# A change to a kernel

A Trainium2 kernel in Tile. Each change is traced through the code before it is run; then its result is given, and at the end why.

## The inputs

From the reference program:

~~~python
D_MODEL = 2048
BATCH = 1
SEQ = 256
DEPTH = 1
N_META = 16
D_MIX = 2 * D_MODEL
D_CONV = D_MIX // 2
CONV_GROUPS = 16
SHORT_CONV_W = 3
D_SSM = D_MIX - D_CONV
SSM_HEAD_DIM = 64
SSM_HEADS = D_SSM // SSM_HEAD_DIM
SSM_GROUPS = 8
SSM_HEADS_PER_GROUP = SSM_HEADS // SSM_GROUPS
SSM_STATE = 128
SSM_CONV_W = 4
CHUNK = 128
SSD_FRONT_PAD = CHUNK - N_META
D_XBC = D_SSM + 2 * SSM_GROUPS * SSM_STATE
D_IN_PROJ = 3 * D_CONV + D_SSM + D_XBC + SSM_HEADS
D_FF = 4 * D_MODEL
EPS = 1e-6
DT_MIN = 1e-3
DT_MAX = 1e-1
kernel_name = "hymba_shortconv_ssd_hybrid_layer"
_first_inputs = setup_inputs
_narrow_inputs = setup_inputs
~~~

The reference program's inputs, by name, type and shape:

~~~text
x: float32 [1, 256, 2048]
meta_tokens: float32 [16, 2048]
w_in: float32 [1, 2048, 12320]
short_conv_w: float32 [1, 3, 2048]
conv_norm_g: float32 [1, 2048]
ssm_conv_w: float32 [1, 4, 4096]
ssm_conv_b: float32 [1, 4096]
dt_bias: float32 [1, 32]
a_log: float32 [1, 32]
d_skip: float32 [1, 32]
ssm_norm_g: float32 [1, 2048]
w_out: float32 [1, 4096, 2048]
pre_mix_g: float32 [1, 2048]
post_mix_g: float32 [1, 2048]
pre_mlp_g: float32 [1, 2048]
post_mlp_g: float32 [1, 2048]
w_ff1: float32 [1, 2048, 8192]
w_ff2: float32 [1, 8192, 2048]
~~~

## The kernel

This version passes the check below.

~~~python
from contextlib import ExitStack
import numpy as np
import concourse.bass as bass
import concourse.tile as tile
from concourse import mybir
from concourse._compat import with_exitstack
F32 = mybir.dt.float32
F32R = mybir.dt.float32r
BF16 = mybir.dt.bfloat16
AF = mybir.ActivationFunctionType
ALU = mybir.AluOpType
AX = mybir.AxisListType
P = 128
D = 2048
SEQ = 256
META = 16
T = SEQ + META
KD = D // P
DFF = 4 * D
NFF = DFF // P
NCONV = 16
NGRP = 8
EPS = 1e-6
NFINE = 3
O_B, O_C, O_V, O_Z, O_X = 0, 2048, 4096, 6144, 8192
O_SB, O_SC, O_DT = 10240, 11264, 12288
V_G0, V_G2, V_GCN, V_GSN, V_SCW, V_CW, V_CB, V_DSK, V_DTB, V_AL = (
    0, 16, 32, 48, 64, 112, 240, 272, 288, 289)
NV = 290
C_ID, C_MASK, C_REP, C_SEL, C_M4, C_OZ, C_HOT, C_NS = (
    0, 128, 256, 384, 392, 396, 397, 403)
NCST = 787
def bc(ap, axis, shape):
    return ap.unsqueeze(axis).broadcast_to(shape)
@with_exitstack
def hymba_layer(ctx: ExitStack, tc: tile.TileContext, ht, x, meta, vec, cst, g1, g3,
                w_in, w_out, w_ff1, w_ff2, out):
    nc = tc.nc
    PSUM = bass.MemoryType.PSUM
    mm = nc.tensor.matmul
    tr = nc.tensor.transpose
    stt = nc.vector.scalar_tensor_tensor
    ts = nc.vector.tensor_scalar
    mul = nc.vector.tensor_mul
    act = nc.scalar.activation
    const = ctx.enter_context(tc.tile_pool(name="const", bufs=1))
    ring = ctx.enter_context(tc.tile_pool(name="ring", bufs=3))
    yctx = ctx.enter_context(ExitStack())
    nrm = yctx.enter_context(tc.tile_pool(name="nrm", bufs=1, side="right"))
    pm = ctx.enter_context(tc.tile_pool(name="pm", bufs=4, space=PSUM))
    pa = ctx.enter_context(tc.tile_pool(name="pa", bufs=3, space=PSUM))
    pn = ctx.enter_context(tc.tile_pool(name="pn", bufs=1, space=PSUM))
    def banks(i):
        if i % 2 == 0:
            return [pm.tile([P, 512], F32, tag="mm", name="mm") for _ in range(4)]
        return ([pa.tile([P, 512], F32, tag="aux", name="mm") for _ in range(3)]
                + [pn.tile([P, 512], F32, tag="n", name="mm")])
    def auxbank():
        return pa.tile([P, 512], F32, tag="aux", name="aux")
    def rsqrt(r, v, t):
        act(t, v, AF.Sqrt)
        nc.vector.reciprocal(r, t)
        stt(t, r, -0.5, v, op0=ALU.mult, op1=ALU.mult)
        mul(t, t, r)
        stt(r, t, 1.5, r, op0=ALU.add, op1=ALU.mult)
    aux, clock = [], [0]
    def later(delay, fn):
        aux.append((clock[0] + delay, fn))
    def chain(steps):
        if steps:
            (delay, fn), rest = steps[0], steps[1:]
            def run():
                fn()
                chain(rest)
            later(delay, run)
    def pump():
        clock[0] += 1
        due = [a for a in aux if a[0] <= clock[0]]
        if due:
            first = min(due, key=lambda a: a[0])
            aux.remove(first)
            first[1]()
    def drain():
        while aux:
            pump()
    def kp(w, k0, nk, c0, n):
        return w[k0 * P:(k0 + nk) * P, c0:c0 + n].rearrange("(k p) n -> p k n", p=P)
    groups = []
    for q in range(4):
        conv, ssm = [("c", q), ("v", q), ("b", q)], [("s", 2 * q), ("s", 2 * q + 1)]
        groups += [("z", q)] + (conv + ssm if q == 0 else ssm + conv)
    pieces = []
    for kind, i in groups:
        for j in range(4):
            if kind == "s":
                segs = [(0, O_X + 256 * i, 256), (256, O_SB + P * i, P), (384, O_SC + P * i, P)]
            else:
                base = {"z": O_Z, "c": O_C, "v": O_V, "b": O_B}[kind]
                segs = [(0, base + 512 * i, 512)]
            pieces.append((4, [(d, d + n, kp(w_in, 4 * j, 4, c, n)) for d, c, n in segs]))
    k_out = [2 * (8 * half + 2 * q + i) for q in range(4) for half in range(2) for i in range(2)]
    k_ff = list(range(0, NFF, 2))
    base_out = len(pieces)
    pieces += [(2, [(0, 1024, kp(w_out, k, 2, 1024 * h, 1024))]) for h in range(2) for k in k_out]
    base_ff1 = len(pieces)
    pieces += [(4, [(0, 512, kp(w_ff1, 4 * j, 4, 512 * n, 512))]) for n in range(16) for j in range(4)]
    base_ff2 = len(pieces)
    pieces += [(2, [(0, 1024, kp(w_ff2, k, 2, 1024 * h, 1024))]) for h in range(2) for k in k_ff]
    parts = {}
    def load(i):
        if i >= len(pieces) or i in parts:
            return
        nk, segs = pieces[i]
        raw, wh, wl = (
            ring.tile([P, 2048], d, tag=t, name=t, bufs=n).rearrange("p (k n) -> p k n", k=nk)
            for t, d, n in (("raw", F32, 3), ("wh", F32R, 3), ("wl", F32R, 2)))
        step = 1 if i < NFINE else nk
        for k in range(0, nk, step):
            ks = slice(k, k + step)
            for lo, hi, src in segs:
                nc.sync.dma_start(raw[:, ks, lo:hi], src[:, ks])
        step = nk // 4 or 1 if i < NFINE or any(b - 3 <= i < b + 4 for b in (base_ff1,)) else max(1, nk // 2)
        for k in range(0, nk, step):
            ks = slice(k, k + step)
            nc.scalar.copy(wh[:, ks], raw[:, ks])
            nc.vector.tensor_sub(wl[:, ks], raw[:, ks], wh[:, ks])
        parts[i] = (wh, wl)
    def piece(i):
        for d in range(3):
            load(i + d)
        return parts.pop(i) if i in parts else None
    vec_sb = const.tile([P, NV], F32, name="vec_sb")
    cst_sb = const.tile([P, NCST], F32, name="cst_sb")
    ident = cst_sb[:, C_ID:C_ID + P]
    ones = const.tile([P, P], F32, name="ones")
    nc.vector.memset(ones, 1.0)
    nsel = nrm.tile([P, 6, 64], F32R, name="nsel")
    hot = nrm.tile([P, 6, P], F32R, name="hot")
    rhl = nrm.tile([P, SEQ], F32R, name="rhl")
    def vcol(i):
        return vec_sb[:, i:i + 1]
    ybuf = yctx.enter_context(tc.tile_pool(name="ybuf", bufs=1, side="right"))
    yt = [ybuf.tile([P, 2, SEQ], F32, tag=f"y{i}", name=f"y{i}") for i in range(16)]
    def scratch(tag, dtype=F32):
        t = nrm.tile([P, 2, SEQ], dtype, tag=tag, name=tag)
        return t.rearrange("p a b -> p (a b)")
    quarters = {}
    def sumsq(q, y2, rows):
        sq, sqh, sql = scratch("sq"), scratch("sqh", F32R), scratch("sql", F32R)
        act(sq, y2.rearrange("p a b -> p (a b)"), AF.Square)
        nc.scalar.copy(sqh, sq)
        nc.vector.tensor_sub(sql, sq, sqh)
        def products():
            if q not in quarters:
                quarters[q] = [pn.tile([P, 512], F32, tag="n", name="nps"), 0]
            ps, n = quarters[q]
            for t in range(2):
                for s_ in (sqh, sql):
                    mm(ps[:64, :SEQ], lhsT=nsel[:, rows[t]], rhs=s_[:, t * SEQ:(t + 1) * SEQ],
                       start=(n == 0), stop=(n == 15))
                    n += 1
            quarters[q][1] = n
            if n == 16:
                norm_rows(q)
                chain([(6 if i == 0 else 1, lambda i=i: norm_apply(q, i)) for i in range(4)])
        later(3, products)
    def norm_rows(q):
        ps = quarters[q][0]
        v = scratch("nv")[:64, :SEQ]
        rt = scratch("nr")[:64]
        r, t = rt[:, :SEQ], rt[:, SEQ:]
        ts(v, ps[:64, :SEQ], EPS, None, op0=ALU.add)
        rsqrt(r, v, t)
        nc.vector.tensor_copy(rhl[:64], r)
        nc.vector.tensor_sub(rhl[32:64], r[32:64], rhl[32:64])
    def norm_apply(q, i):
        rb = auxbank()
        if i < 2:
            y2, gcol, slots = yt[2 * q + i], V_GCN + 4 * q + 2 * i, (2 * i, 2 * i + 1)
        else:
            y2, gcol, slots = yt[8 + 2 * q + i - 2], V_GSN + 4 * q + 2 * (i - 2), (2 + i,)
        for n, slot in enumerate(slots):
            mm(rb[:, n * SEQ:(n + 1) * SEQ], lhsT=hot[:, slot], rhs=rhl, start=True, stop=True)
        for t in range(2):
            n = t if i < 2 else 0
            stt(y2[:, t], y2[:, t], vcol(gcol + t), rb[:, n * SEQ:(n + 1) * SEQ],
                op0=ALU.mult, op1=ALU.mult)
    with ExitStack() as p1:
        xp = p1.enter_context(tc.tile_pool(name="xp", bufs=1, side="right"))
        sp = p1.enter_context(tc.tile_pool(name="sp", bufs=1))
        XH = [xp.tile([P, T], F32R, name=f"XH{k}") for k in range(KD)]
        XL = [xp.tile([P, T], F32R, name=f"XL{k}") for k in range(KD)]
        R0 = xp.tile([P, T], F32, name="R0")
        R0sq = xp.tile([P, T], F32, name="R0sq")
        dtt = xp.tile([P, 4, 32], F32, name="dtt")
        hlx = xp.tile([P, 2, P], F32, name="hlx")
        ah = xp.tile([P, 2, 4, P], F32R, name="ah")
        idb = xp.tile([P, P], BF16, name="idb")
        mkb = xp.tile([P, 4, P], BF16, name="mkb")
        xs0 = sp.tile([P, 2, T], F32, tag="xs", name="hs0", bufs=2)
        hs = [xs0[:, 0], xs0[:, 1]] + [yt[k].rearrange("p a b -> p (a b)")[:, :T] for k in range(2, KD)]
        nc.scalar.dma_start(vec_sb, vec)
        wdt = sp.tile([P, 2, 256], F32, tag="xd", name="wdt").rearrange("p a b -> p (a b)")
        for k in range(KD):
            nc.sync.dma_start(hs[k], ht[k * P:(k + 1) * P, :])
            if k % 4 == 0 and k < 12:
                load(k // 4)
        nc.scalar.dma_start(cst_sb, cst)
        nc.scalar.dma_start(wdt.rearrange("p (k n) -> p k n", k=KD), kp(w_in, 0, KD, O_DT, 32))
        rq = xp.tile([P, 3, 3], F32, name="rq")
        def split_input(k):
            act(XH[k], hs[k], AF.Copy, scale=vcol(V_G0 + k))
            stt(XL[k], hs[k], vcol(V_G0 + k), XH[k].bitcast(F32), op0=ALU.mult, op1=ALU.subtract)
        def norm_input(k):
            xg = sp.tile([P, T], F32, tag="acc", name="xg", bufs=3)
            stt(xg, hs[k], vcol(V_G0 + k), R0, op0=ALU.mult, op1=ALU.mult)
            nc.scalar.copy(XH[k], xg)
            nc.vector.tensor_sub(XL[k], xg, XH[k])
        def input_norms():
            v, r, t = rq[:, 0], rq[:, 1], rq[:, 2]
            nc.vector.memset(v, 0.0)
            for i, (src, n) in enumerate(((meta, META), (x[:P], P), (x[P:], P))):
                xn = ring.tile([P, 2048], F32, tag="raw", name="xn")[:n]
                nc.sync.dma_start(xn, src)
                act(xn, xn, AF.Square, accum_out=v[:n, i:i + 1])
            ts(v, v, 1.0 / D, EPS, op0=ALU.mult, op1=ALU.add)
            rsqrt(r, v, t)
            dg = sp.tile([P, T], F32, tag="th", name="dg", bufs=2)
            ps = auxbank()
            for i, (lo, n) in enumerate(((0, META), (META, P), (META + P, P))):
                ts(dg[:n, lo:lo + n], ident[:n, :n], r[:n, i:i + 1], None, op0=ALU.mult)
                mm(ps[:, lo:lo + n], lhsT=ones[:n], rhs=dg[:n, lo:lo + n], start=True, stop=True)
            nc.scalar.copy(R0, ps[:, :T])
            act(R0sq, R0, AF.Square)
        def small(tag, dtype=F32):
            if tag not in ("e", "d", "sts"):
                return scratch(tag, dtype)
            shape = [P, 2, 256] if tag == "sts" else [P, 4, P]
            t = sp.tile(shape, dtype, tag=tag, name="dt_" + tag, bufs=1 if tag == "sts" else 2)
            return t.rearrange("p a b -> p (a b)")
        dts = {}
        def dt_proj():
            wdh = small("sqh", F32R)
            wdl = small("sql", F32R)
            nc.scalar.copy(wdh, wdt)
            nc.vector.tensor_sub(wdl, wdt, wdh)
            dp = auxbank()
            for k in range(KD):
                ks = slice(32 * k, 32 * (k + 1))
                mm(dp[:32, :T], lhsT=wdh[:, ks], rhs=XH[k], start=(k == 0), stop=False)
                mm(dp[:32, :T], lhsT=wdh[:, ks], rhs=XL[k], start=False, stop=False)
                mm(dp[:32, :T], lhsT=wdl[:, ks], rhs=XH[k], start=False, stop=(k == KD - 1))
            dv = small("sts")[:32, :T]
            mul(dv, dp[:32, :T], R0[:32])
            ts(dv, dv, vec_sb[:32, V_DTB:V_DTB + 1], None, op0=ALU.add)
            dts["dv"] = dv
        def dt_softplus():
            dv = dts["dv"]
            da, ds_, dq, dpo, dt_ = (small(n)[:32, :T] for n in ("sq", "nv", "nr", "e", "d"))
            stt(da, dv, -1.0, dv, op0=ALU.mult, op1=ALU.max)
            act(da, da, AF.Exp, scale=-1.0)
            ts(dq, da, 2.0, None, op0=ALU.add)
            nc.vector.reciprocal(dq, dq)
            mul(ds_, da, dq)
            mul(dq, ds_, ds_)
            ts(dpo, dq, 1.0 / 15.0, None, op0=ALU.mult)
            for n in (13, 11, 9, 7, 5, 3):
                stt(dpo, dpo, 1.0 / n, dq, op0=ALU.add, op1=ALU.mult)
            stt(dpo, dpo, 1.0, ds_, op0=ALU.add, op1=ALU.mult)
            ts(dv, dv, 0.0, None, op0=ALU.max)
            stt(dt_, dpo, 2.0, dv, op0=ALU.mult, op1=ALU.add)
            dts["dt"] = dt_
        def dt_decay():
            dt_ = dts["dt"]
            one1 = small("nr")
            ad, acs = small("sq")[:32, :T], small("nv")
            nc.vector.memset(one1, 1.0)
            nc.vector.memset(acs, 0.0)
            an = sp.tile([32, 1], F32, tag="an", name="an")
            act(an, vec_sb[:32, V_AL:V_AL + 1], AF.Exp)
            ts(ad, dt_, an, -1.0, op0=ALU.mult, op1=ALU.mult)
            for a, b in ((0, META), (META, META + P), (META + P, T)):
                nc.vector.tensor_tensor_scan(acs[:32, a:b], one1[:32, :b - a], ad[:, a:b], 0.0,
                                             op0=ALU.mult, op1=ALU.add)
            dd = small("sts")[:32, :META + P]
            for a, b in ((0, META), (META, META + P)):
                act(dd[:, a:b], acs[:32, a:b], AF.Exp, bias=acs[:32, b - 1:b], scale=-1.0)
            mul(dd, dd, dt_[:, :META + P])
            tq = auxbank()
            tr(tq[:, 0:32], dt_[:, META:META + P], ident[:32, :32])
            tr(tq[:, 32:64], dt_[:, META + P:T], ident[:32, :32])
            tr(tq[:, 64:96], dd[:, META:META + P], ident[:32, :32])
            tr(tq[:META, 96:128], dd[:, :META], ident[:32, :32])
            nc.vector.tensor_copy(dtt[:, 0:3].rearrange("p a b -> p (a b)"), tq[:, 0:96])
            nc.vector.tensor_copy(dtt[:META, 3], tq[:META, 96:128])
            dts["acs"] = acs
        def dt_stack():
            acs = dts["acs"]
            rep = auxbank()
            mm(rep[:, :SEQ], lhsT=cst_sb[:, C_REP:C_REP + P], rhs=acs[:, META:T], start=True, stop=True)
            ahi, alo = small("sqh", F32R)[:, :SEQ], small("sq")[:, :SEQ]
            nc.vector.tensor_copy(ahi, rep[:, :SEQ])
            nc.vector.tensor_sub(alo, rep[:, :SEQ], ahi)
            ahf = ahi.bitcast(F32)
            m4 = cst_sb[:, C_M4:C_M4 + 4]
            nc.vector.memset(hlx[0:64], 1.0)
            for c in range(2):
                cs = slice(P * c, P * (c + 1))
                ts(hlx[64:96, c], ahf[64:96, cs], -1.0, None, op0=ALU.mult)
                ts(hlx[96:128, c], alo[96:128, cs], -1.0, None, op0=ALU.mult)
                for lo, hi, src in ((0, 32, ahf), (32, 64, alo)):
                    mul(ah[lo:hi, c], bc(src[lo:hi, cs], 1, [32, 4, P]),
                                         bc(m4[lo:hi], 2, [32, 4, P]))
                for lo, hi in ((64, 96), (96, 128)):
                    nc.vector.tensor_copy(ah[lo:hi, c], bc(m4[lo:hi], 2, [32, 4, P]))
        def dt_consts():
            nc.vector.tensor_copy(idb, ident)
            nc.vector.tensor_copy(mkb, bc(cst_sb[:, C_MASK:C_MASK + P], 1, [P, 4, P]))
            ts(vec_sb[:, V_CW:V_DSK], vec_sb[:, V_CW:V_DSK], 0.5, None, op0=ALU.mult)
            nc.vector.tensor_copy(nsel.rearrange("p i m -> p (i m)"), cst_sb[:, C_NS:C_NS + 384])
            for i in range(6):
                nc.vector.tensor_copy(hot[:, i], cst_sb[:, C_HOT + i:C_HOT + i + 1].broadcast_to([P, P]))
            nc.vector.memset(rhl.bitcast(F32), 0.0)
        pers = p1.enter_context(tc.tile_pool(name="pers", bufs=1))
        xem, bmt = [], []
        for i in range(2):
            a = pers.tile([P, 256], F32, name=f"xem{i}")
            b = pers.tile([P, P], F32, name=f"bmt{i}")
            nc.gpsimd.memset(a, 0.0)
            nc.gpsimd.memset(b, 0.0)
            xem.append(a)
            bmt.append(b)
        def conv4(ps, ft, width, off, dst):
            n = off + width
            raw = sp.tile([P, T], F32, tag="ev", name="ev", bufs=2)
            nc.scalar.copy(raw[:, :n], ps)
            acc = sp.tile([P, T], F32, tag="acc", name="acc", bufs=3)[:, :width]
            th = sp.tile([P, T], F32, tag="th", name="th", bufs=2)[:, :width]
            act(acc, raw[:, off:n], AF.Identity, scale=vcol(V_CW + 96 + ft), bias=vcol(V_CB + ft))
            for k in (2, 1, 0):
                s = 3 - k
                a0 = max(0, s - off)
                stt(acc[:, a0:], raw[:, off - s + a0:n - s], vcol(V_CW + 32 * k + ft), acc[:, a0:],
                    op0=ALU.mult, op1=ALU.add)
            act(th, acc, AF.Tanh)
            stt(dst, th, 1.0, acc, op0=ALU.add, op1=ALU.mult)
        sz = {}
        def heads(ap):
            return ap.rearrange("p (h d) -> p h d", h=4)
        def ssd(g, xs, bf, cf):
            xe, bm = xem[g % 2], bmt[g % 2]
            sel = cst_sb[:, C_SEL + g:C_SEL + g + 1]
            xd = sp.tile([P, 2, 256], F32, tag="xd", name="xd")
            xe1 = sp.tile([P, 256], F32, tag="xe1", name="xe1")
            b1 = sp.tile([P, P], F32, tag="b1", name="b1")
            cb = sp.tile([P, 2, P], F32, tag="cb", name="cb")
            sts = sp.tile([P, 2, 256], F32, tag="sts", name="sts")
            es, ds = [], []
            got = {}
            def dts_of(i, n):
                return bc(dtt[:n, i, 4 * g:4 * g + 4], 2, [n, 4, 64])
            def flip_x():
                t1 = auxbank()
                for c in range(2):
                    for t in range(2):
                        tr(t1[:, (2 * c + t) * P:(2 * c + t + 1) * P],
                           xs[:, t, META + P * c:META + P * (c + 1)], ident)
                for c in range(2):
                    mul(heads(xd[:, c]), heads(t1[:, c * 256:(c + 1) * 256]), dts_of(c, P))
                mul(heads(xe1), heads(t1[:, 0:256]), dts_of(2, P))
            def flip_b():
                t2 = auxbank()
                for t in range(2):
                    tr(t2[:META, t * P:(t + 1) * P], xs[:, t, :META], ident)
                tr(t2[:META, 256:384], bf[:, :META], ident)
                tr(t2[:, 384:512], bf[:, META:META + P], ident)
                mul(heads(xe[:META]), heads(t2[:META, 0:256]), dts_of(3, META))
                nc.scalar.copy(bm[:META], t2[:META, 256:384])
                nc.scalar.copy(b1, t2[:, 384:512])
            def c_times_b():
                cbp = auxbank()
                for c in range(2):
                    mm(cbp[:, c * P:(c + 1) * P], lhsT=bf[:, META + P * c:META + P * (c + 1)],
                       rhs=cf[:, P * c:P * (c + 1)], start=True, stop=True)
                nc.scalar.copy(cb.rearrange("p a b -> p (a b)"), cbp[:, :256])
                lz = sp.tile([P, P], F32R, tag="lz", name="lz")
                ts(lz, cst_sb[:, C_OZ:C_OZ + 1].broadcast_to([P, P]), sel, None, op0=ALU.mult)
                got["lz"] = lz
            def states():
                s_ = auxbank()
                mm(s_[:, 0:256], lhsT=bm, rhs=xe, start=True, stop=True)
                mm(s_[:, 256:512], lhsT=b1, rhs=xe1, start=True, stop=True)
                nc.scalar.copy(sts[:, 0], s_[:, 0:256])
                mul(heads(sts[:, 1]), heads(sts[:, 0]), got["last"].unsqueeze(2).broadcast_to([P, 4, 64]))
                nc.vector.tensor_add(sts[:, 1], sts[:, 1], s_[:, 256:512])
            def from_start(c):
                def run():
                    pe = auxbank()
                    mm(pe, lhsT=got["lz"], rhs=ah[:, c].rearrange("p r l -> p (r l)"), start=True, stop=True)
                    e = sp.tile([P, 4, P], F32, tag="e", name="e", bufs=2)
                    act(e.rearrange("p r l -> p (r l)"), pe, AF.Exp)
                    es.append(e)
                    lg = sp.tile([P, P], F32R, tag="lg", name="lg", bufs=2)
                    ts(lg, hlx[:, c], sel, None, op0=ALU.mult)
                    got["lg"] = lg
                    if c == 0:
                        got["last"] = sp.tile([P, 4], F32, tag="last", name="last")
                        nc.scalar.copy(got["last"], e[:, :, P - 1])
                    mul(e, e, bc(cf[:, P * c:P * (c + 1)], 1, [P, 4, P]))
                return run
            def within(c):
                def run():
                    pd = auxbank()
                    mm(pd, lhsT=idb, rhs=mkb.rearrange("p r l -> p (r l)"), start=True, stop=False)
                    mm(pd, lhsT=got["lg"], rhs=ah[:, c].rearrange("p r l -> p (r l)"), start=False, stop=True)
                    d_ = sp.tile([P, 4, P], F32, tag="d", name="d_", bufs=2)
                    act(d_.rearrange("p r l -> p (r l)"), pd, AF.Exp)
                    ds.append(d_)
                    mul(d_, d_, bc(cb[:, c], 1, [P, 4, P]))
                return run
            def outputs(c):
                def run():
                    if c == 0:
                        got["y"] = auxbank()
                    yp = got["y"]
                    for t in range(2):
                        cols = slice(t * 256 + c * P, t * 256 + (c + 1) * P)
                        for first in (True, False):
                            for j in range(2):
                                r = 2 * t + j
                                hsl = slice(r * 64, (r + 1) * 64)
                                mm(yp[64 * j:64 * (j + 1), cols],
                                   lhsT=xd[:, c, hsl] if first else sts[:, c, hsl],
                                   rhs=ds[c][:, r] if first else es[c][:, r],
                                   start=first, stop=not first)
                return run
            def gate():
                y2 = yt[8 + g]
                for t in range(2):
                    stt(y2[:, t], xs[:, t, META:], vcol(V_DSK + 2 * g + t),
                        got["y"][:, t * SEQ:(t + 1) * SEQ], op0=ALU.mult, op1=ALU.add)
                stt(y2, sz.pop(g), 0.5, y2, op0=ALU.mult, op1=ALU.mult)
            def norm():
                sumsq(g // 2, yt[8 + g], (4 + g % 2, 4 + g % 2))
            chain([(2, flip_x), (1, flip_b), (1, c_times_b), (1, from_start(0)), (1, within(0)),
                   (1, states), (1, from_start(1)), (1, within(1)), (2, outputs(0)), (1, outputs(1)),
                   (1, gate), (1, norm)])
        t_lo = {"z": META, "b": META, "c": META - 2, "v": META - 2}
        for gi, (kind, idx) in enumerate(groups):
            raw_x = gi < 4
            ps = banks(0 if gi != 1 else 1)
            if kind == "s":
                xs = sp.tile([P, 2, T], F32, tag="xs", name="xs", bufs=2)
                bf = sp.tile([P, T], F32, tag="bf", name="bf", bufs=2)
                cf = sp.tile([P, SEQ], F32, tag="cf", name="cf", bufs=2)
            elif kind == "z":
                for g in (2 * idx, 2 * idx + 1):
                    sz[g] = sp.tile([P, 2, SEQ], F32, tag="sz", name="sz", bufs=2)
            elif kind == "c":
                cs_t = sp.tile([P, 4, SEQ + 2], F32, tag="cs", name="cs_t")
            for j in range(4):
                wh, wl = piece(4 * gi + j)
                if gi == 0:
                    for k in range(4 * j, 4 * j + 4):
                        split_input(k)
                    if j == 2:
                        input_norms()
                elif gi == 4:
                    for k in range(4 * j, 4 * j + 4):
                        norm_input(k)
                for f in range(4):
                    fs = slice(f * P, (f + 1) * P)
                    if kind == "s":
                        lo = 0 if f < 3 else META - 4
                    else:
                        lo = t_lo[kind]
                    n = T - lo
                    o = ps[f][:, :n]
                    for k in range(4):
                        kk = 4 * j + k
                        mm(o, lhsT=wh[:, k, fs], rhs=XH[kk][:, lo:], start=(kk == 0), stop=False)
                        mm(o, lhsT=wh[:, k, fs], rhs=XL[kk][:, lo:], start=False, stop=False)
                        mm(o, lhsT=wl[:, k, fs], rhs=XH[kk][:, lo:], start=False, stop=(kk == KD - 1))
                    if j < 3:
                        pump()
                        continue
                    if kind == "s":
                        if f < 2:
                            conv4(o, 2 * idx + f, T, 0, xs[:, f])
                        elif f == 2:
                            conv4(o, 16 + idx, T, 0, bf)
                        else:
                            conv4(o, 24 + idx, SEQ, 4, cf)
                    elif kind == "z":
                        if raw_x:
                            zr = sp.tile([P, T], F32, tag="acc", name="zr", bufs=3)[:, :SEQ]
                            mul(zr, o, R0[:, META:])
                            o = zr
                        th = sp.tile([P, T], F32, tag="th", name="th", bufs=2)
                        act(th[:, :SEQ], o, AF.Tanh, scale=0.5)
                        stt(sz[2 * idx + f // 2][:, f % 2], th[:, :SEQ], 1.0, o, op0=ALU.add, op1=ALU.mult)
                    elif kind == "c":
                        if raw_x:
                            mul(cs_t[:, f], o, R0sq[:, META - 2:])
                        else:
                            nc.scalar.copy(cs_t[:, f], o)
                    elif kind == "v":
                        ft = 4 * idx + f
                        q = sp.tile([P, SEQ + 2], F32, tag="q", name="q")
                        mul(q, cs_t[:, f], o)
                        yy = yt[2 * idx + f // 2][:, f % 2]
                        act(yy, q[:, 2:], AF.Copy, scale=vcol(V_SCW + 32 + ft))
                        stt(yy, q[:, 1:SEQ + 1], vcol(V_SCW + 16 + ft), yy, op0=ALU.mult, op1=ALU.add)
                        stt(yy, q[:, 0:SEQ], vcol(V_SCW + ft), yy, op0=ALU.mult, op1=ALU.add)
                    else:
                        yy = yt[2 * idx + f // 2][:, f % 2]
                        mul(yy, yy, o)
                        if raw_x:
                            mul(yy, yy, R0[:, META:])
                        if f % 2:
                            later(1, lambda q=idx, i=f // 2: sumsq(q, yt[2 * q + i], (2 * i, 2 * i + 1)))
                    pump()
            if gi == 1:
                chain([(1, dt_proj), (2, dt_softplus), (2, dt_decay), (4, dt_stack), (1, dt_consts)])
            if kind == "s":
                ssd(idx, xs, bf, cf)
    jit = ctx.enter_context(tc.tile_pool(name="jit", bufs=3))
    left = ctx.enter_context(tc.tile_pool(name="left", bufs=1))
    def tok_stationary(base, korder, src, parity, dst, gain, ssq, done):
        npc = len(korder)
        split = {}
        def prep(i):
            load(base + i)
            if i >= 2 * npc or i in split:
                return
            yh = jit.tile([P, 2, SEQ], F32R, tag="jh", name="jh")
            yl = jit.tile([P, 2, SEQ], F32R, tag="jl", name="jl")
            s = src[korder[i % npc] // 2]
            nc.scalar.copy(yh, s)
            nc.vector.tensor_sub(yl, s, yh)
            split[i] = (yh, yl)
        for h in range(2):
            four = banks(parity + h)
            ps = [four[:2], four[2:]]
            for step in [[i] for i in range(npc - 2)] + [[npc - 2, npc - 1]]:
                for i in step:
                    for d in range(3):
                        prep(npc * h + i + d)
                for blk in range(2):
                    bs = slice(blk * P, (blk + 1) * P)
                    for nb in range(2):
                        ns = slice(512 * nb, 512 * (nb + 1))
                        o = ps[blk][nb]
                        for i in step:
                            wh, wl = parts[base + npc * h + i]
                            yh, yl = split[npc * h + i]
                            for k in range(2):
                                first = i == 0 and k == 0
                                last = i == npc - 1 and k == 1
                                mm(o, lhsT=yh[:, k, bs], rhs=wh[:, k, ns], start=first, stop=False)
                                mm(o, lhsT=yh[:, k, bs], rhs=wl[:, k, ns], start=False, stop=False)
                                mm(o, lhsT=yl[:, k, bs], rhs=wh[:, k, ns], start=False, stop=last)
                        pump()
                        if step[-1] == npc - 1:
                            ns = slice(1024 * h + 512 * nb, 1024 * h + 512 * (nb + 1))
                            square_sum(o, ssq[:, blk, 2 * h + nb:2 * h + nb + 1])
                            mul(dst[:, blk, ns], o, gain[:, ns])
                    if h == 1 and step[-1] == npc - 1:
                        done(blk)
    def square_sum(ap, total):
        junk = left.tile([P, 512], F32, tag="junk", name="junk", bufs=2)
        act(junk, ap, AF.Square, accum_out=total)
    def rstd(dst, sums):
        nc.vector.reduce_sum(rv[:, 0:1], sums, axis=AX.X)
        ts(rv[:, 0:1], rv[:, 0:1], 1.0 / D, EPS, op0=ALU.mult, op1=ALU.add)
        rsqrt(dst, rv[:, 0:1], rv[:, 1:2])
    hres = left.tile([P, 2, D], F32, name="hres")
    ssq = left.tile([P, 3, 2, 4], F32, name="ssq")
    rr = left.tile([P, 3, 2], F32, name="rr")
    rv = left.tile([P, 2], F32, name="rv")
    R2 = left.tile([P, SEQ], F32, name="R2")
    dg2 = left.tile([P, 2, P], F32, name="dg2")
    xpool = ExitStack()
    xr = xpool.enter_context(tc.tile_pool(name="xr", bufs=1))
    xt = xr.tile([P, 2, D], F32, name="xt")
    gt = xr.tile([P, D], F32, name="g1t")
    nc.scalar.dma_start(gt, g1.partition_broadcast(P).rearrange("p a b -> p (a b)"))
    for blk in range(2):
        nc.scalar.dma_start(xt[:, blk], x[blk * P:(blk + 1) * P, :])
    def residual(blk):
        r = rr[:, 0, blk:blk + 1]
        rstd(r, ssq[:, 0, blk])
        for nb in range(4):
            ns = slice(512 * nb, 512 * (nb + 1))
            stt(hres[:, blk, ns], hres[:, blk, ns], r, xt[:, blk, ns], op0=ALU.mult, op1=ALU.add)
    tok_stationary(base_out, k_out, yt, 0, hres, gt, ssq[:, 0], residual)
    drain()
    xpool.close()
    yctx.close()
    h2pool = ExitStack()
    h2p = h2pool.enter_context(tc.tile_pool(name="h2p", bufs=1))
    hbp = ctx.enter_context(tc.tile_pool(name="hbp", bufs=1, side="right"))
    hb = [hbp.tile([P, 2, SEQ], F32, tag=f"h{i}", name=f"h{i}") for i in range(NFF // 2)]
    H2 = [[h2p.tile([P, SEQ], F32R, tag=f"h2{a}{k}", name=f"h2{a}{k}") for a in "hl"] for k in range(KD)]
    for blk in range(2):
        bs = slice(blk * P, (blk + 1) * P)
        tps = [pm.tile([P, 512], F32, tag="mm", name="tp") for _ in range(4)]
        for k in range(KD):
            tp = tps[k % 4][:, (k // 4) * P:(k // 4 + 1) * P]
            tr(tp, hres[:, blk, k * P:(k + 1) * P], ident)
            act(H2[k][0][:, bs], tp, AF.Copy, scale=vcol(V_G2 + k))
            stt(H2[k][1][:, bs], tp, vcol(V_G2 + k), H2[k][0][:, bs].bitcast(F32),
                op0=ALU.mult, op1=ALU.subtract)
    def second_norm():
        for blk in range(2):
            for nb in range(4):
                square_sum(hres[:, blk, 512 * nb:512 * (nb + 1)], ssq[:, 1, blk, nb:nb + 1])
            rstd(rr[:, 1, blk:blk + 1], ssq[:, 1, blk])
            ts(dg2[:, blk], ident, rr[:, 1, blk:blk + 1], None, op0=ALU.mult)
        def spread():
            r2p = pm.tile([P, 512], F32, tag="mm", name="r2p")
            for blk in range(2):
                mm(r2p[:, blk * P:(blk + 1) * P], lhsT=ones, rhs=dg2[:, blk], start=True, stop=True)
            nc.scalar.copy(R2, r2p[:, :SEQ])
        later(3, spread)
    tpool = h2pool.enter_context(tc.tile_pool(name="tpool", bufs=3))
    for n in range(16):
        ps = banks(n + 1)
        for j in range(4):
            wh, wl = piece(base_ff1 + 4 * n + j)
            for f in range(4):
                fs = slice(f * P, (f + 1) * P)
                o = ps[f][:, :SEQ]
                for k in range(4):
                    kk = 4 * j + k
                    hh, hl = H2[kk]
                    mm(o, lhsT=wh[:, k, fs], rhs=hh, start=(kk == 0), stop=False)
                    mm(o, lhsT=wh[:, k, fs], rhs=hl, start=False, stop=False)
                    mm(o, lhsT=wl[:, k, fs], rhs=hh, start=False, stop=(kk == KD - 1))
                pump()
                if j == 3:
                    ft = 4 * n + f
                    t_ = tpool.tile([P, SEQ], F32, tag="t", name="t_")
                    stt(t_, o, 0.0, R2, op0=ALU.max, op1=ALU.mult)
                    act(hb[ft // 2][:, ft % 2], t_, AF.Square)
            if n == 0 and j == 0:
                second_norm()
    h2pool.close()
    fr = ctx.enter_context(tc.tile_pool(name="fr", bufs=1))
    fg = fr.tile([P, 2, D], F32, name="fg")
    g3t = fr.tile([P, D], F32, name="g3t")
    nc.scalar.dma_start(g3t, g3.partition_broadcast(P).rearrange("p a b -> p (a b)"))
    def result(blk):
        r = rr[:, 2, blk:blk + 1]
        rstd(r, ssq[:, 2, blk])
        for nb in range(4):
            ns = slice(512 * nb, 512 * (nb + 1))
            stt(fg[:, blk, ns], fg[:, blk, ns], r, hres[:, blk, ns], op0=ALU.mult, op1=ALU.add)
            nc.sync.dma_start(out[blk * P:(blk + 1) * P, ns], fg[:, blk, ns])
    tok_stationary(base_ff2, k_ff, hb, 1, fg, g3t, ssq[:, 2], result)
def _constants():
    c = np.zeros((P, NCST), np.float32)
    p = np.arange(P)
    c[p, C_ID + p] = 1.0
    c[:, C_MASK:C_MASK + P] = np.where(p[None, :] >= p[:, None], 0.0, -1e30)
    c[p % 32, C_REP + p] = 1.0
    for g in range(NGRP):
        c[:, C_SEL + g] = (p % 32) // 4 == g
    for r in range(4):
        c[:, C_M4 + r] = (p % 32) % 4 == r
    c[:, C_OZ] = p < 64
    for i in range(6):
        c[:, C_HOT + i] = (p % 32 == i) & (p < 64)
        for m in (i, 32 + i):
            c[:, C_NS + 64 * i + m] = 1.0 / 128 if i < 4 else 1.0 / 256
    return c
def kernel(**inputs):
    import concourse.bacc as bacc
    from concourse.bass_utils import run_bass_kernel_spmd
    a = {k: np.asarray(v) for k, v in inputs.items()}
    def cols(v):
        return np.asarray(v).reshape(-1, P).T
    vec = np.concatenate([
        cols(a["pre_mix_g"][0]), cols(a["pre_mlp_g"][0]), cols(a["conv_norm_g"][0]),
        cols(a["ssm_norm_g"][0]),
        *[cols(a["short_conv_w"][0, k]) for k in range(3)],
        *[cols(a["ssm_conv_w"][0, k]) for k in range(4)],
        cols(a["ssm_conv_b"][0]),
        cols(np.repeat(a["d_skip"][0], 64)),
        np.tile(a["dt_bias"][0], 4)[:, None], np.tile(a["a_log"][0], 4)[:, None],
    ], axis=1)
    arrays = {
        "ht": np.ascontiguousarray(np.concatenate([a["meta_tokens"], a["x"][0]], axis=0).T),
        "x": np.ascontiguousarray(a["x"][0]),
        "meta": np.ascontiguousarray(a["meta_tokens"]),
        "vec": np.ascontiguousarray(vec),
        "cst": _constants(),
        "g1": np.ascontiguousarray(a["post_mix_g"]),
        "g3": np.ascontiguousarray(a["post_mlp_g"]),
        "w_in": np.ascontiguousarray(a["w_in"][0]),
        "w_out": np.ascontiguousarray(a["w_out"][0]),
        "w_ff1": np.ascontiguousarray(a["w_ff1"][0]),
        "w_ff2": np.ascontiguousarray(a["w_ff2"][0]),
    }
    nc = bacc.Bacc("TRN2", target_bir_lowering=False, num_devices=1)
    args = [nc.dram_tensor(n, v.shape, F32, kind="ExternalInput").ap() for n, v in arrays.items()]
    args.append(nc.dram_tensor("out", (SEQ, D), F32, kind="ExternalOutput").ap())
    with tile.TileContext(nc) as tc:
        hymba_layer(tc, *args)
    r = run_bass_kernel_spmd(nc, [arrays], core_ids=[0])
    return r.results[0]["out"].reshape(1, SEQ, D)
~~~

## The check

Each version is built for the chip and then run in the instruction-level simulator with its race detector on. The run must end, and the outputs must be finite and agree with the reference within bounds. A version can fail by a data race, a semaphore race, a deadlock, NaN or inf, wrong values, a read of memory that it has not written, or a refusal by the build. The simulator fills memory that was never written with NaN and refuses most reads of bytes that still belong to an earlier tile. Tile gives a tile its slot at its first write; tiles of one tag take their slots in the order in which the code first writes them, while other ready work may be reordered; a deadlock over slots is found when the kernel is built. The race detector takes semaphore waits and drains, with what follows from them, as order. Queue order serves between TensorE's matmuls and transposes, except in the row-tile case below; on another engine it does not order a compute instruction's write after an earlier compute instruction's read, whatever the distance. It also counts as data races, when nothing orders them, two engines on one PSUM bank and 32-partition quadrant, reads included; two matmuls from different row tiles of one tiling mode into one bank and quadrant; and two Pool instructions in which different Q7 cores both read or both write the same 16 partitions, the cores being counted from each operand's start partition. A wait on an engine's compute instruction covers its earlier compute instructions. Most reads of SBUF or PSUM bytes last written under another tensor's name are refused, padding included.

## Change 1, to the kernel above

~~~diff
--- before.py
+++ after.py
@@ -21,7 +21,6 @@
 NCONV = 16
 NGRP = 8
 EPS = 1e-6
-NFINE = 3
 O_B, O_C, O_V, O_Z, O_X = 0, 2048, 4096, 6144, 8192
 O_SB, O_SC, O_DT = 10240, 11264, 12288
 V_G0, V_G2, V_GCN, V_GSN, V_SCW, V_CW, V_CB, V_DSK, V_DTB, V_AL = (
@@ -107,28 +106,30 @@
     base_ff2 = len(pieces)
     pieces += [(2, [(0, 1024, kp(w_ff2, k, 2, 1024 * h, 1024))]) for h in range(2) for k in k_ff]
     parts = {}
+    def fetch(i):
+        nk = pieces[i][0]
+        return [ring.tile([P, 2048], d, tag=t, name=t, bufs=n).rearrange("p (k n) -> p k n", k=nk)
+                for t, d, n in (("raw", F32, 3), ("wh", F32R, 3), ("wl", F32R, 2))]
+    def rows_in(i, raw, ks):
+        for lo, hi, src in pieces[i][1]:
+            nc.sync.dma_start(raw[:, ks, lo:hi], src[:, ks])
+    def halve(raw, wh, wl, ks):
+        nc.scalar.copy(wh[:, ks], raw[:, ks])
+        nc.vector.tensor_sub(wl[:, ks], raw[:, ks], wh[:, ks])
     def load(i):
         if i >= len(pieces) or i in parts:
             return
-        nk, segs = pieces[i]
-        raw, wh, wl = (
-            ring.tile([P, 2048], d, tag=t, name=t, bufs=n).rearrange("p (k n) -> p k n", k=nk)
-            for t, d, n in (("raw", F32, 3), ("wh", F32R, 3), ("wl", F32R, 2)))
-        step = 1 if i < NFINE else nk
+        nk = pieces[i][0]
+        raw, wh, wl = fetch(i)
+        rows_in(i, raw, slice(0, nk))
+        step = 1 if base_ff1 - 3 <= i < base_ff1 + 4 else nk // 2
         for k in range(0, nk, step):
-            ks = slice(k, k + step)
-            for lo, hi, src in segs:
-                nc.sync.dma_start(raw[:, ks, lo:hi], src[:, ks])
-        step = nk // 4 or 1 if i < NFINE or any(b - 3 <= i < b + 4 for b in (base_ff1,)) else max(1, nk // 2)
-        for k in range(0, nk, step):
-            ks = slice(k, k + step)
-            nc.scalar.copy(wh[:, ks], raw[:, ks])
-            nc.vector.tensor_sub(wl[:, ks], raw[:, ks], wh[:, ks])
+            halve(raw, wh, wl, slice(k, k + step))
         parts[i] = (wh, wl)
     def piece(i):
         for d in range(3):
             load(i + d)
-        return parts.pop(i) if i in parts else None
+        return parts[i]
     vec_sb = const.tile([P, NV], F32, name="vec_sb")
     cst_sb = const.tile([P, NCST], F32, name="cst_sb")
     ident = cst_sb[:, C_ID:C_ID + P]
@@ -199,18 +200,24 @@
         mkb = xp.tile([P, 4, P], BF16, name="mkb")
         xs0 = sp.tile([P, 2, T], F32, tag="xs", name="hs0", bufs=2)
         hs = [xs0[:, 0], xs0[:, 1]] + [yt[k].rearrange("p a b -> p (a b)")[:, :T] for k in range(2, KD)]
-        nc.scalar.dma_start(vec_sb, vec)
         wdt = sp.tile([P, 2, 256], F32, tag="xd", name="wdt").rearrange("p a b -> p (a b)")
-        for k in range(KD):
-            nc.sync.dma_start(hs[k], ht[k * P:(k + 1) * P, :])
-            if k % 4 == 0 and k < 12:
-                load(k // 4)
-        nc.scalar.dma_start(cst_sb, cst)
-        nc.scalar.dma_start(wdt.rearrange("p (k n) -> p k n", k=KD), kp(w_in, 0, KD, O_DT, 32))
+        warm = xp.tile([P, 1], F32, name="warm")
+        act(warm, ones[:, 0:1], AF.Square)
+        nc.sync.dma_start(vec_sb, vec)
+        nc.gpsimd.dma_start(cst_sb, cst)
+        nc.gpsimd.dma_start(wdt.rearrange("p (k n) -> p k n", k=KD), kp(w_in, 0, KD, O_DT, 32))
         rq = xp.tile([P, 3, 3], F32, name="rq")
         def split_input(k):
+            if k % 4 == 0:
+                first.append(fetch(k // 4))
+                parts[k // 4] = first[-1][1:]
+            one = slice(k % 4, k % 4 + 1)
+            nc.sync.dma_start(hs[k], ht[k * P:(k + 1) * P, :])
+            rows_in(k // 4, first[-1][0], one)
+            halve(*first[-1], one)
             act(XH[k], hs[k], AF.Copy, scale=vcol(V_G0 + k))
             stt(XL[k], hs[k], vcol(V_G0 + k), XH[k].bitcast(F32), op0=ALU.mult, op1=ALU.subtract)
+        first = []
         def norm_input(k):
             xg = sp.tile([P, T], F32, tag="acc", name="xg", bufs=3)
             stt(xg, hs[k], vcol(V_G0 + k), R0, op0=ALU.mult, op1=ALU.mult)
@@ -445,6 +452,11 @@
             chain([(2, flip_x), (1, flip_b), (1, c_times_b), (1, from_start(0)), (1, within(0)),
                    (1, states), (1, from_start(1)), (1, within(1)), (2, outputs(0)), (1, outputs(1)),
                    (1, gate), (1, norm)])
+        def product(o, wh, wl, k, f, kk, lo):
+            fs = slice(f * P, (f + 1) * P)
+            mm(o, lhsT=wh[:, k, fs], rhs=XH[kk][:, lo:], start=(kk == 0), stop=False)
+            mm(o, lhsT=wh[:, k, fs], rhs=XL[kk][:, lo:], start=False, stop=False)
+            mm(o, lhsT=wl[:, k, fs], rhs=XH[kk][:, lo:], start=False, stop=(kk == KD - 1))
         t_lo = {"z": META, "b": META, "c": META - 2, "v": META - 2}
         for gi, (kind, idx) in enumerate(groups):
             raw_x = gi < 4
@@ -459,28 +471,33 @@
             elif kind == "c":
                 cs_t = sp.tile([P, 4, SEQ + 2], F32, tag="cs", name="cs_t")
             for j in range(4):
-                wh, wl = piece(4 * gi + j)
                 if gi == 0:
-                    for k in range(4 * j, 4 * j + 4):
-                        split_input(k)
-                    if j == 2:
-                        input_norms()
+                    for k in range(4 * j, min(4 * j + 8, KD)):
+                        if k // 4 not in parts or k > 4 * j + 3 and k % 4:
+                            split_input(k)
+                if gi > 0 or j == 3:
+                    for d in range(3):
+                        load(4 * gi + j + d)
+                if gi == 1 and j == 1:
+                    input_norms()
+                wh, wl = parts[4 * gi + j]
+                if gi == 0:
+                    pass
                 elif gi == 4:
                     for k in range(4 * j, 4 * j + 4):
                         norm_input(k)
+                if gi == 0:
+                    for k in range(4):
+                        for f in range(4):
+                            product(ps[f][:, :SEQ], wh, wl, k, f, 4 * j + k, META)
                 for f in range(4):
-                    fs = slice(f * P, (f + 1) * P)
                     if kind == "s":
                         lo = 0 if f < 3 else META - 4
                     else:
                         lo = t_lo[kind]
-                    n = T - lo
-                    o = ps[f][:, :n]
-                    for k in range(4):
-                        kk = 4 * j + k
-                        mm(o, lhsT=wh[:, k, fs], rhs=XH[kk][:, lo:], start=(kk == 0), stop=False)
-                        mm(o, lhsT=wh[:, k, fs], rhs=XL[kk][:, lo:], start=False, stop=False)
-                        mm(o, lhsT=wl[:, k, fs], rhs=XH[kk][:, lo:], start=False, stop=(kk == KD - 1))
+                    o = ps[f][:, :T - lo]
+                    for k in range(4 if gi else 0):
+                        product(o, wh, wl, k, f, 4 * j + k, lo)
                     if j < 3:
                         pump()
                         continue
~~~

### Trace

1. The hunks in order.
   - Hunk 1 removes `NFINE`.
   - Hunk 2 splits `load` into `fetch` (tags raw 3, wh 3, wl 2), `rows_in` and `halve`. `piece` now returns `parts[i]` without popping.
   - Hunk 3 drops the up-front loads of `hs` and pieces 0 to 2. It adds `warm`, moves `vec_sb` to the sync queue and `cst_sb`/`wdt` to the gpsimd queue, and makes `split_input(k)` fetch, load and halve one k.
   - Hunk 4 adds `product`.
   - Hunk 5 calls `split_input` under a new condition, moves `input_norms()` to `gi == 1 and j == 1`, and puts k outside f for `gi == 0`.

2. Hunks 1 and 2. No printed line of the new version uses `NFINE`. In `load`, nk is 4 or 2, so `nk // 2` is 2 or 1, and step 1 covers the pieces around `base_ff1`; every k row of a piece is halved. Since `parts` keeps its entries, `load` returns early for a used piece, and no piece index is used in two phases. `tok_stationary` already read `parts[base + ...]` without popping. Past the last piece `load` returns, and `piece` is called only from `base_ff1`, with valid indices. This closes.

3. Hunk 3, operands. `act(warm, ones[:, 0:1], AF.Square)` reads `ones`, which `nc.vector.memset(ones, 1.0)` writes earlier. `warm` is [P,1] F32 in SBUF and nothing reads it. The plain F32 DMAs on gpsimd have equal dtypes and SBUF destinations. `vec_sb` is loaded before `vcol(V_G0 + k)` is read, and `cst_sb` before `ident`. `first = []` comes after the def but before the first call. Space growth is the slot of `warm`: 4 bytes a partition, padded to 32. This closes.

4. Hunk 5, the split loop, by hand. The condition is `k // 4 not in parts or k > 4 * j + 3 and k % 4`, read as A or (B and C).
   - j=0, k=0: 0 is not in the empty `parts`, so `split_input(0)` runs, and `parts[k // 4] = first[-1][1:]` puts 0 into `parts`.
   - j=0, k=1: A is false now, and B is 1 > 3, false. Skipped. k=2 and k=3 are skipped the same way.
   - j=0, k=4: 1 is not in `parts`; runs. k=5, 6, 7: B and C hold; run.
   - j=1, range(4, 12): k=4..7 are skipped, already done; k=8 runs by A, 9..11 by B and C.
   - j=2, range(8, 16): 8..11 skipped, 12 by A, 13..15 by B and C.
   - j=3, range(12, 16): none run.
   So k = 1, 2 and 3 are never split in group 0.

5. Does another line supply k = 1, 2, 3? The writers of `XH[k]` and `XL[k]` are `split_input` and `norm_input`, and `norm_input` runs only at gi == 4. Piece 0 is also in `parts`, so a `load(0)` would return at once; none is issued in any case, because the guard is `gi > 0 or j == 3`. Rows 1..3 of piece 0's raw, wh and wl therefore have no writer.
   The reader follows at once: for gi 0, j 0, `product(ps[f][:, :SEQ], wh, wl, k, f, 4 * j + k, META)` with k=1 runs `mm(o, lhsT=wh[:, k, fs], rhs=XH[kk][:, lo:], ...)` on `wh[:, 1]` and `XH[1]`. Neither was written before; `XH[1]` is a whole tile with no write ahead of the read, so it has not even received a slot. No order of the ready work can help, since the only later write of `XH[1]` comes after this read in the code.

6. Do the two loop orders of group 0 accumulate properly? Each bank `ps[f]` opens with `start=(kk == 0)` and closes at kk=15 with wl. The four groups lie in four different banks, so the interleaving over f is safe: the Trainium skill's page on PSUM says that the clear covers only the bank holding the output. This part closes.

7. Ring slots for group 0. Trip j=0 fetches pieces 0 and 1, j=1 piece 2, j=2 piece 3; wl has two slots, and piece 2's first write comes after the products of piece 0 in the code. At j=3, `load(5)` needs the wl slot of piece 3, released by that trip's matmuls, which need nothing from piece 5. No cycle here.

8. The move of `input_norms`. Group 0 is `("z", 0)`. Its epilogue at j=3 runs `mul(zr, o, R0[:, META:])`, because `raw_x = gi < 4`. `R0` is written only by `nc.scalar.copy(R0, ps[:, :T])` in `input_norms`, now at gi 1, j 1. That is a second read ahead of any write, also certain.

9. Aux banks under the move. Group 1, `("c", 0)`, uses `banks(1)`: three "aux" tiles of the `pa` pool with `bufs=3`, plus the "n" bank. They are first written by the matmuls of gi 1, j 0. `input_norms` at j 1 then wants a fourth through `ps = auxbank()`. The first of the three is released only after `mul(cs_t[:, f], o, R0sq[:, META - 2:])` at j 3, which needs `R0sq`, which needs that fourth tile. First writes of one tag follow code order, so this is a cycle over slots, which the build would find if it gets that far.
   Before the change the call stood at gi 0, j 2, ahead of group 1's banks, and the cycle did not exist.

10. Which is met first? The read of `XH[1]` and `wh[:, 1]` stands in the first trip of the first group, ahead of the z epilogue and of group 1. `XH[1]` is read as a tile with no slot, so the trouble is already present when that matmul is handled, before the scheduling can stick at the fourth aux tile. If the builder lets a read without a write through, the slot cycle of step 9 would be reported instead; the printed lines do not settle how it treats such a read.

11. Ranking. First, the read of never-written `XH[1..3]` and of rows 1..3 of piece 0, certain on every schedule. Second, `R0` read before it is written. Third, the aux-slot cycle, also certain and the main alternative. The forecast is a failure on a read of memory that was never written.

Verdict before the run: it reads memory that it has not written, or goes out of bounds (chance of passing: 2 in 100).

### Result

The version deadlocked.

~~~text
DeadlockException: Deadlock detected!
Tile lz_2180 (needed by I-2181, InstTensorScalarPtr from kernel.py::394) is waiting for a slot of tag 'lz' (without tag= or offset=, a tile's tag is its name) of pool 'sp' (bufs=1); all of that tag's slots are held by lz_1817.
Tile aux_573 (needed by I-575, InstMatmult from kernel.py::239) is waiting for a slot of tag 'aux' (without tag= or offset=, a tile's tag is its name) of pool 'pa' (bufs=3); all of that tag's slots are held by mm_487, mm_488, mm_489.
Tile mm_1123 (needed by I-1135, InstMatmult from kernel.py::457) is waiting for a slot of tag 'mm' (without tag= or offset=, a tile's tag is its name) of pool 'pm' (bufs=4); all of that tag's slots are held by mm_746, mm_747, mm_748, mm_749.
Tile wh_1184 (needed by I-1187, InstTensorCopy from kernel.py::117) is waiting for a slot of tag 'wh' (without tag= or offset=, a tile's tag is its name) of pool 'ring' (bufs=3); all of that tag's slots are held by wh_1048, wh_1128, wh_962.
Tile wl_1129 (needed by I-1132, InstTensorTensor from kernel.py::118) is waiting for a slot of tag 'wl' (without tag= or offset=, a tile's tag is its name) of pool 'ring' (bufs=2); all of that tag's slots are held by wl_1049, wl_963.
Tile raw_1297 (needed by I-1300, InstDMACopy from kernel.py::115) is waiting for a slot of tag 'raw' (without tag= or offset=, a tile's tag is its name) of pool 'ring' (bufs=3); all of that tag's slots are held by raw_1127, raw_1183, raw_1239.
If the tiles on a line above must be live at the same time, raise bufs= for their tag or give some of them another tag.
  line 725, in kernel: with tile.TileContext(nc) as tc:
~~~

## Trying a fix

Step 9 found this cycle: aux_573 is the fourth aux tile, wanted by `input_norms`, while mm_487, mm_488 and mm_489 are group 1's three banks. Moving the call into group 0 also cures step 8; a new range cures steps 4 and 5. The other lines likely follow.

~~~diff
--- before.py
+++ after.py
@@ -473,11 +473,10 @@
             for j in range(4):
                 if gi == 0:
-                    for k in range(4 * j, min(4 * j + 8, KD)):
-                        if k // 4 not in parts or k > 4 * j + 3 and k % 4:
-                            split_input(k)
+                    for k in range(4 * j + 4 if j else 0, min(4 * j + 8, KD)):
+                        split_input(k)
                 if gi > 0 or j == 3:
                     for d in range(3):
                         load(4 * gi + j + d)
-                if gi == 1 and j == 1:
+                if gi == 0 and j == 2:
                     input_norms()
                 wh, wl = parts[4 * gi + j]
~~~

Group 0 accumulates in the pm banks, so `input_norms` finds a free aux tile and writes `R0` before the z epilogue and `R0sq` before group 1. The ranges 0-7, 8-11, 12-15 and empty split each k once, one piece ahead. The three `xn` tiles take raw slots whose release needs no later work. A small risk remains in ring order and the moved DMAs, since the deadlock kept the build from finishing and the simulator from running. Chance of passing: 91 in 100.

The patched version passed the check.

The pass confirms that, with both edits in, no slot cycle is left and no unwritten row or `R0` is read; neither edit was run alone, nor the patched version on a chip. The patch cures the faults. It gives up the later place of `input_norms()` and keeps the rest. Giving group 1 `banks(0)` is another place to break the cycle, but the z epilogue would still read `R0` too early.

## Why change 1 failed

Tile's slot rule decides, as the check's text and the message give it: tiles of one tag are first written in code order, and a later one waits for a release when all of that tag's slots are held. Before change 1 the call stood at gi 0, j 2, while group 0 used the `pm` banks, so `aux` was free and `R0` and `R0sq` were written before every epilogue that reads them.

On a chip. The build stops while the instructions are being ordered, so no program exists and nothing reaches a chip.

The trace in hindsight. Step 9 found the cycle with the right tiles. Step 11 ranked it third, and step 10 gave the ground: "the trouble is already present when that matmul is handled". That assumed that the builder stops at a read of a tile with no earlier write. The check's text says that a deadlock over slots is found when the kernel is built, whereas it is the simulator that fills never-written memory with NaN, and a version that does not build never reaches the simulator. That text alone put step 9 first. The message lists no refused read and names tiles as late as `lz_2180`.

Steps 4, 5 and 8 hold by recount: the condition skips k = 1, 2, 3, and the z epilogue reads `R0` before its write. The failing run showed neither, and the patched version has neither: each k is split once, and the norms are computed at gi 0, j 2.

To carry over. When a call that allocates from a shared tag moves, count the tag's slots live at the new place, and check whether their release needs that call's own result. Rank such a cycle, found at build, ahead of faults that only a simulated run reports.
